# A change to a kernel

A Trainium2 kernel in Tile for eight cores. Each change is traced through the code before it is run; then its result is given, and at the end why.

## The inputs

From the reference program:

~~~python
D_MODEL = 1024
BATCH = 1
SEQ = 2048
DEPTH = 1
N_META = 16
HEAD_DIM = 64
N_HEADS = D_MODEL // HEAD_DIM
N_KV_HEADS = N_HEADS // 4
GQA_GROUP = N_HEADS // N_KV_HEADS
WINDOW = 128
ATTN_BLOCK = 128
ROPE_THETA = 500000.0
ROPE_DIM = HEAD_DIM // 4
ML_HEADS = 4
ML_V_DIM = D_MODEL // ML_HEADS
ML_QK_DIM = ML_V_DIM // 2
ML_CHUNK = 64
CONV_WIDTH = 4
RMS_EPS = 1e-6
LN_EPS = 1e-6
NEG_BIG = -1e30
ATTN_WIDTH = N_HEADS * HEAD_DIM
KV_WIDTH = N_KV_HEADS * HEAD_DIM
ML_QK_WIDTH = ML_HEADS * ML_QK_DIM
ML_WIDTH = ML_HEADS * ML_V_DIM
SPLIT_SIZES = (ATTN_WIDTH, KV_WIDTH, KV_WIDTH, ATTN_WIDTH,
               2 * ML_QK_WIDTH, ML_WIDTH, ML_HEADS, ML_HEADS, ML_WIDTH, ML_WIDTH,
               D_MODEL, D_MODEL)
IN_WIDTH = sum(SPLIT_SIZES)
SPLIT_POINTS = tuple(int(c) for c in np.cumsum(SPLIT_SIZES)[:-1])
kernel_name = "hybrid_swa_sink_mlstm_gated_merge"
_drawn_inputs = setup_float32
def setup_float32(seed: int = 0) -> dict:
    key = jax.random.key(0)
    ks = jax.random.split(key, 16)
    nrm = jax.random.normal
    x = nrm(ks[0], (BATCH, SEQ, D_MODEL), jnp.float32)
    meta_tokens = nrm(ks[1], (N_META, D_MODEL), jnp.float32)
    norm_pre = 1.0 + 0.01 * nrm(ks[2], (DEPTH, D_MODEL), jnp.float32)
    w_in = nrm(ks[3], (DEPTH, D_MODEL, IN_WIDTH), jnp.float32) * D_MODEL ** -0.5
    attn_sinks = 0.5 * nrm(ks[4], (DEPTH, N_HEADS), jnp.float32)
    conv_w = nrm(ks[5], (DEPTH, CONV_WIDTH, 2 * ML_QK_WIDTH), jnp.float32) * CONV_WIDTH ** -0.5
    conv_b = 0.01 * nrm(ks[6], (DEPTH, 2 * ML_QK_WIDTH), jnp.float32)
    i_bias = 0.1 * nrm(ks[7], (DEPTH, ML_HEADS), jnp.float32)
    f_bias = 3.0 + 3.0 * jax.random.uniform(ks[8], (DEPTH, ML_HEADS), jnp.float32)
    mlstm_gate_bias = jnp.concatenate([i_bias, f_bias], axis=-1)
    mlstm_head_norm = 1.0 + 0.01 * nrm(ks[9], (DEPTH, ML_WIDTH), jnp.float32)
    w_attn_out = nrm(ks[10], (DEPTH, ATTN_WIDTH, D_MODEL), jnp.float32) * ATTN_WIDTH ** -0.5
    w_mlstm_out = nrm(ks[11], (DEPTH, ML_WIDTH, D_MODEL), jnp.float32) * ML_WIDTH ** -0.5
    w_out = nrm(ks[12], (DEPTH, D_MODEL, D_MODEL), jnp.float32) * D_MODEL ** -0.5
    norm_post = 1.0 + 0.01 * nrm(ks[13], (DEPTH, D_MODEL), jnp.float32)
    return {"x": x, "meta_tokens": meta_tokens, "norm_pre": norm_pre, "w_in": w_in,
            "attn_sinks": attn_sinks, "conv_w": conv_w, "conv_b": conv_b,
            "mlstm_gate_bias": mlstm_gate_bias, "mlstm_head_norm": mlstm_head_norm,
            "w_attn_out": w_attn_out, "w_mlstm_out": w_mlstm_out, "w_out": w_out,
            "norm_post": norm_post}
def setup_float32(seed=0):
    import zlib
    import numpy as np
    out = dict(_drawn_inputs(seed))
    spreads = {}
    factors = {'norm_pre': 3.849,
     'attn_sinks': 64.0,
     'conv_b': 64.0,
     'mlstm_head_norm': 51.111,
     'norm_post': 43.069}
    for name, (base, spread) in spreads.items():
        noise = np.random.default_rng([zlib.crc32(name.encode()), seed]).standard_normal(out[name].shape)
        drawn = base * np.exp(spread * noise) if base else spread * noise
        out[name] = __import__('jax').numpy.asarray(drawn.astype(out[name].dtype))
    for name, factor in factors.items():
        out[name] = (out[name] * factor).astype(out[name].dtype)
    return out
def setup_inputs():
    return {k: jnp.asarray(v).astype(jnp.bfloat16) for k, v in setup_float32(0).items()}
~~~

## The kernel

This version passes the check below. Parts that the changes do not touch are left out, as marked.

~~~python
import contextlib
import numpy as np
import ml_dtypes
from concourse import bass, mybir
from concourse.libnrt import PhysicalAddress, get_dma_mask_from_physical, logical_to_physical_core_id
BF = mybir.dt.bfloat16
F32 = mybir.dt.float32
AF = mybir.ActivationFunctionType
ALU = mybir.AluOpType
AX = mybir.AxisListType
NPBF = ml_dtypes.bfloat16
D = 1024
NT = 400
M0, H0, O0 = 125, 141, 144
# ... lines 15 to 18 left out
GROUPS = [list(range(8))]
HV = 129
# ... lines 21 to 23 left out
WB = (272, 275)
def input_shard_spec():
    return {}
def _tables():
    inv = (500000.0 ** (-np.arange(0, 16, 2, dtype=np.float32) / np.float32(16))).astype(np.float32)
    pc = np.zeros((8, 128, 2 * NT + WB[0] + WB[1]), np.float32)
    pc[:, :, 0:NT] = 1.0
# ... lines 31 to 34 left out
    for c in range(8):
# ... lines 36 to 39 left out
        for h in range(2):
            for half in range(2):
                r = h * 64 + half * 8
                pc[c, r : r + 8, 0:NT] = np.cos(ang)
                pc[c, r : r + 8, NT : 2 * NT] = np.sin(ang)
# ... lines 45 to 47 left out
        pc[c, :, o : o + 125] = m0[:, 0:125]
        pc[c, :, o + 141 : o + 272] = m0[:, 125:256]
        o += WB[0]
        pc[c, :, o + 16 : o + 19] = NEG
        pc[c, :, o + 19 : o + 275] = m1
# ... lines 53 to 59 left out
    cf = np.concatenate([np.eye(128), trin], axis=1).astype(np.float32)
    sc = np.zeros((8, 128, 8), np.float32)
    for c in range(8):
        sc[c, :, 0] = 1.0 if c == 0 else 0.0
        sc[c, :, 1] = 0.0 if c == 0 else 1.0
        sc[c, :, 2 + c // 2] = 1.0
    sel4 = np.zeros((4, 4 * 128), np.float32)
    for h in range(4):
        sel4[h, h * 128 : (h + 1) * 128] = 1.0
    return pc, cb, cf, sc, sel4
def _route(arm, rank):
    phys = logical_to_physical_core_id(arm.logical - arm.logical % 8 + rank, arm.node_id_4)
    pa = PhysicalAddress.from_phys(phys, node_id=arm.node_id_4)
    return pa, get_dma_mask_from_physical(arm.pa.phys, phys)
def kernel(tc, ins, outs):
    nc = tc.nc
    V, S, G, T = nc.vector, nc.scalar, nc.gpsimd, nc.tensor
    out = outs[0]
    x = ins["x"]
    w_in = ins["w_in"]
    meta = ins["meta_tokens"]
    pc_np, cb_np, cf_np, sc_np, sel4_np = _tables()
    t_pc = nc.inline_tensor(pc_np.astype(NPBF), name="t_pc")
    t_cb = nc.inline_tensor(cb_np.astype(NPBF), name="t_cb")
    t_cf = nc.inline_tensor(cf_np, name="t_cf")
    t_sc = nc.inline_tensor(sc_np, name="t_sc")
    t_sel4 = nc.inline_tensor(sel4_np, name="t_sel4")
    pid = nc.sync.partition_id()
    with contextlib.ExitStack() as st:
        cst = st.enter_context(tc.tile_pool(name="cst", bufs=1))
        act = st.enter_context(tc.tile_pool(name="act", bufs=1))
# ... lines 91 to 131 stand in the diff
        nc.sync.dma_start(
# ... lines 133 to 141 stand in the diff
        gpost = cst.tile([128, D], BF, name="gpost")
        wz = wk.tile([128, 512], BF, name="wz", tag="junk")
        V.memset(wz[:], 0.0)
# ... lines 145 to 158 stand in the diff
        gpre, ghead, cvb, cvw = prm[:, 0:8], prm[:, 8:16], prm[:, 16:24], prm[:, 24:56]
        uT = act.tile([128, 8, NT], BF, name="uT")
        def norm_tile(xt, n, col, on_act):
            ss = wk.tile([128, 1], F32, name="ss")
            junk = wk.tile([128, D], BF, name="junk", tag="junk")
            if on_act:
                S.activation(junk[:n], xt[:n], AF.Square, accum_out=ss[:n])
# ... lines 166 to 173 stand in the diff
            for k in range(8):
                T.transpose(pt[:, k, 0:n], xs[:n, k * 128 : (k + 1) * 128], idb[0:n, 0:n])
            return pt
        def put_uT(pt, n, col):
# ... lines 178 to 189 stand in the diff
        cvqb = cst.tile([128, 4], F32, name="cvqb")
        V.tensor_scalar(cvqb[:], prm[:, 16:20], SQ, None, ALU.mult)
        cvqw = cst.tile([128, 4, 4], F32, name="cvqw")
        V.tensor_scalar(cvqw[:], prm[:, 24:56].rearrange("p (i a) -> p i a", a=8)[:, :, 0:4], SQ, None, ALU.mult)
        gbf = cst.tile([36, 1], F32, name="gbf")
        V.tensor_copy(gbf[:], gb[:])
        hb = wk.tile([128, 8, 3], F32, name="hb")
        V.tensor_scalar(hb[:], uT[:, :, H0:O0], sc[:, 1:2], None, ALU.mult)
        V.scalar_tensor_tensor(uT[:, :, H0:O0], uT[:, :, H0 - 3 : H0], sc[:, 0:1], hb[:], ALU.mult, ALU.add)
        def projT(ps, w, lsl, c0, n):
            for k in range(8):
                T.matmul(ps, w[:, k, lsl], uT[:, k, c0 : c0 + n], start=(k == 0), stop=(k == 7))
        def projN(ps, t0, tn, w, csl):
            for k in range(8):
                T.matmul(ps, uT[:, k, t0 : t0 + tn], w[:, k, csl], start=(k == 0), stop=(k == 7))
        vx = act.tile([128, 2, 4, 2, 130], BF, name="vx")
        V.memset(vx[:, :, :, :, 128:130], 1.0)
        wg = cst.tile([128, 8, 36], BF, name="wg36")
# ... lines 208 to 210 left out
        def put_v(ci, w):
            for ti in range(2):
                ps = pmm.tile([128, 512], F32, name="ps", tag="mm")
                projN(ps[:], O0 + 128 * ti, 128, w, slice(0, 512))
                S.copy(
                    vx[:, ti, 2 * ci : 2 * ci + 2, :, 0:128], ps[:].rearrange("p (h u v) -> p h u v", h=2, u=2)
                )
        psg = pmm.tile([36, NK], F32, name="psg", tag="mm")
        projT(psg[:], wg, slice(0, 36), M0, NK)
# ... lines 220 to 222 left out
        for h in range(4):
            ps = pmm.tile([128, 512], F32, name="ps", tag="mm")
            projT(ps[:, 0:NK], wmk, slice(h * 128, (h + 1) * 128), M0, NK)
            S.copy(rawk[:, h, 3:278], ps[:, 0:NK])
# ... lines 227 to 229 left out
        psm = pmm.tile([128, 512], F32, name="ps", tag="mm")
        projN(psm[0:16, 0:128], M0, 16, wmvs, slice(0, 128))
        S.copy(vms[:, 0:128], psm[0:16, 0:128])
        rows = act.tile([4, 5, NK], F32, name="rows", tag="gB")
        li, fr, fa, lf, arow = (rows[:, i, :] for i in range(5))
        V.tensor_scalar(li, psg[0:4], gbf[0:4], None, ALU.add)
        V.tensor_scalar(fr, psg[32:36], gbf[32:36], None, ALU.add)
        V.scalar_tensor_tensor(fa, fr, -1.0, fr, ALU.mult, ALU.max)
        S.activation(fa, fa, AF.Exp, scale=-1.0)
        S.activation(fa, fa, AF.Ln, bias=1.0)
# ... lines 240 to 242 left out
        onesr = cst.tile([4, 256], F32, name="onesr")
        V.memset(onesr[:], 1.0)
        brow = act.tile([4, NK], F32, name="brow")
        crow = act.tile([4, NK], F32, name="crow")
        for c0, n in ((0, 16), (19, 256)):
            sl = slice(c0, c0 + n)
            V.tensor_tensor_scan(brow[:, sl], onesr[:, 0:n], lf[:, sl], 0.0, ALU.mult, ALU.add)
            V.tensor_tensor(arow[:, sl], li[:, sl], brow[:, sl], ALU.subtract)
            V.tensor_tensor_scan(crow[:, sl], arow[:, sl], arow[:, sl], -3.0e38, ALU.max, ALU.max)
# ... lines 252 to 258 stand in the diff
        V.tensor_copy(cols[:, 0:2, :], pcol[:, 0:2, :])
        V.tensor_copy(cols[0:16, 2, :], pcol[0:16, 2, :])
        dg = act.tile([4, 16], F32, name="dg")
        V.tensor_scalar(dg[:, 0:4], idf[0:4, 0:4], crow[:, 274:275], None, ALU.mult)
# ... lines 263 to 269 stand in the diff
        wst = act.tile([128, 3, 4], F32, name="wst")
        for ti in range(2):
            V.tensor_tensor(wst[:, ti, :], cols[:, ti, 0:4], AB[:, 0:4], ALU.subtract)
        V.tensor_tensor(wst[0:16, 2, :], cols[0:16, 2, 0:4], AB[0:16, 8:12], ALU.subtract)
        S.activation(wst[:, 0:2, :], wst[:, 0:2, :], AF.Exp)
        S.activation(wst[0:16, 2, :], wst[0:16, 2, :], AF.Exp)
        V.tensor_tensor(wst[0:16, 2, :], wst[0:16, 2, :], sc[0:16, 2:6], ALU.mult)
        m0a = act.tile([128, 4], F32, name="m0a")
        V.tensor_tensor(m0a[:], AB[:, 8:12], AB[:, 12:16], ALU.add)
        V.tensor_tensor(m0a[:], m0a[:], sc[:, 2:6], ALU.mult)
        Mc = act.tile([128, 9], F32, name="Mc")
        V.tensor_reduce(Mc[:, 0:1], m0a[:], AX.X, ALU.add)
        kT = act.tile([128, 4, NK], BF, name="kT")
        cw = cvw.rearrange("p (i a) -> p i a", a=8)
        for h in range(4):
            acc = wk.tile([128, NK], F32, name="acc", tag="acc")
            acc2 = wk.tile([128, NK], F32, name="acc2", tag="acc2")
            G.tensor_scalar(
                acc[:], rawk[:, h, 0:275], cw[:, 0, 4 + h : 5 + h], cvb[:, 4 + h : 5 + h], ALU.mult, ALU.add
            )
            V.scalar_tensor_tensor(acc2[:], rawk[:, h, 1:276], cw[:, 1, 4 + h : 5 + h], acc[:], ALU.mult, ALU.add)
            V.scalar_tensor_tensor(acc[:], rawk[:, h, 2:277], cw[:, 2, 4 + h : 5 + h], acc2[:], ALU.mult, ALU.add)
            V.scalar_tensor_tensor(acc2[:], rawk[:, h, 3:278], cw[:, 3, 4 + h : 5 + h], acc[:], ALU.mult, ALU.add)
            th = wk.tile([128, NK], F32, name="th", tag="th")
            S.activation(th[:], acc2[:], AF.Tanh, scale=0.5)
            V.scalar_tensor_tensor(kT[:, h, :], th[:], 1.0, acc2[:], ALU.add, ALU.mult)
        kw = act.tile([128, 3, 4, 128], BF, name="kw", tag="kw")
        for ti, (c0, n) in enumerate(((19, 128), (147, 128), (0, 16))):
            pk = ptp.tile([128, 4, 128], BF, name="pk", tag="tp")
            for h in range(4):
                T.transpose(pk[:n, h, :], kT[:, h, c0 : c0 + n], idb)
            V.tensor_tensor(
                kw[:n, ti], pk[:n], wst[:n, ti, :].unsqueeze(2).to_broadcast([n, 4, 128]), ALU.mult
            )
        pay = act.tile([128, 8, P1], BF, name="pay", tag="pay")
# ... lines 305 to 317 stand in the diff
        S.copy(Cs[:, 0, :], pmt[:])
        got = act.tile([128, 8, P1], BF, name="got")
        with tc.collective(replica_groups=GROUPS, shared_outs=[got[:]], sems=1) as cc:
            (recv,) = cc.sems
            inc = cc.remote_dma_broadcast_einops(got[:], pay[:], remote_sem=recv, rearrange="R P S F -> S P R F")
            cc.wait_inc(recv, inc, acquire=[got[:]])
        wkv = load_w(w_in, C_AK, 512, "wkv")
        nc.sync.dma_start(out=pcb[:], in_=t_pc[bass.ds(pid, 1), :, :].rearrange("a p f -> (a p) f"))
        kr = act.tile([128, 4, NT], BF, name="kr")
        def rope(dsts, src, cs, ncol):
            pr = pmm.tile([128, 512], F32, name="pr", tag="mm")
            T.matmul(pr[:, 0:ncol], rot, src, start=True, stop=True)
            tmp = wk.tile([128, NT], BF, name="rtmp", tag="rtmp")
            V.tensor_tensor(tmp[:, 0:ncol], pr[:, 0:ncol], sinb[:, cs : cs + ncol], ALU.mult)
            tmc = wk.tile([128, NT], BF, name="rtmc", tag="rtmc")
            G.tensor_tensor(tmc[:, 0:ncol], src, cosb[:, cs : cs + ncol], ALU.mult)
            for dst, rs_ in dsts:
                V.tensor_tensor(dst, tmc[rs_, 0:ncol], tmp[rs_, 0:ncol], ALU.add)
        lo, hi = slice(0, 64), slice(64, 128)
        for g2 in range(2):
            ps = pmm.tile([128, 512], F32, name="ps", tag="mm")
            projT(ps[:, 0:NT], wkv, slice(g2 * 128, (g2 + 1) * 128), 0, NT)
            ks = wk.tile([128, NT], BF, name="ks", tag="ks")
            S.copy(ks[:], ps[:, 0:NT])
            ge, go = 2 * g2, 2 * g2 + 1
# ... lines 343 to 354 stand in the diff
        for hd in range(4):
            i = hd % 2
            S.copy(
                vaB[32 * hd : 32 * hd + 19, :, hd // 2, i * 64 : i * 64 + 64],
                psM[0:19, 0:256].rearrange("p (g d) -> p g d", g=4),
            )
        wq = [load_w(w_in, C_AQ + 512 * i, 512, f"wq{i}") for i in range(2)]
        qr = act.tile([128, 8, 256], BF, name="qr", tag="gA")
        for ct in range(8):
            ps = pmm.tile([128, 512], F32, name="ps", tag="mm")
            projT(ps[:, 0:256], wq[ct // 4], slice((ct % 4) * 128, (ct % 4 + 1) * 128), O0, 256)
            qs = wk.tile([128, 256], BF, name="qs", tag="qs")
            S.copy(qs[:], ps[:, 0:256])
            rope([(qr[:, ct, :], slice(0, 128))], qs[:], O0, 256)
        azs = act.tile([128, 8, 256], BF, name="azs", tag="gB")
        def silu2(dst, ps, n):
            th = wk.tile([128, 256], BF, name="thz", tag="thz")
            S.activation(th[:, 0:n], ps, AF.Tanh, scale=0.5)
            V.scalar_tensor_tensor(dst, th[:, 0:n], 1.0, ps, ALU.add, ALU.mult)
        waz = [load_w(w_in, C_AZ + 512 * i, 512, f"waz{i}") for i in range(2)]
        for ct in range(8):
            ps = pmm.tile([128, 512], F32, name="ps", tag="mm")
            projT(ps[:, 0:256], waz[ct // 4], slice((ct % 4) * 128, (ct % 4 + 1) * 128), O0, 256)
            silu2(azs[:, ct, :], ps[:, 0:256], 256)
        gotf = got[:].rearrange("p r f -> p (r f)").bitcast(F32).rearrange("p (r f) -> p r f", r=8)
        gA, gB = gotf[:, :, 65], gotf[:, :, 66]
        V.tensor_tensor_scan(Mc[:, 1:9], gA, gB, Mc[:, 0:1], ALU.max, ALU.add)
# ... lines 382 to 386 left out
        S.activation(w12[:], w12[:], AF.Exp)
# ... lines 388 to 391 left out
        for j in range(7):
            G.tensor_scalar(Cs[:, j + 1, :], got[:, j, 0:HV], w12[:, 1, j : j + 1], None, ALU.mult)
            V.scalar_tensor_tensor(
                Cs[:, j + 1, :], Cs[:, j, :], w12[:, 0, j : j + 1], Cs[:, j + 1, :], ALU.mult, ALU.add
            )
        S.copy(snd[:, :, 0:HV], Cs[:])
        cin = act.tile([128, 8, P2], BF, name="cin")
        with tc.collective(replica_groups=GROUPS, shared_outs=[cin[:]], sems=1) as cc:
            (recv,) = cc.sems
            inc = cc.remote_dma_broadcast_einops(cin[:], snd[:], remote_sem=recv, rearrange="R P S F -> S P R F")
            cc.wait_inc(recv, inc, acquire=[cin[:]])
        cinf = cin[:].rearrange("p r f -> p (r f)").bitcast(F32).rearrange("p (h u f) -> p h u f", h=4, u=2)
        atz = act.tile([128, 8, 256], BF, name="atz")
# ... lines 405 to 477 stand in the diff
            ps = pmm.tile([128, 512], F32, name="ps", tag="mm")
            projT(ps[:, 0:259], wmq, slice(h * 128, (h + 1) * 128), H0, 259)
            rq = wk.tile([128, 259], BF, name="rq", tag="ks")
            S.copy(rq[:], ps[:, 0:259])
            a1 = wk.tile([128, 256], F32, name="a1", tag="acc")
            a2 = wk.tile([128, 256], F32, name="a2", tag="acc2")
            G.tensor_scalar(a1[:], rq[:, 0:256], cvqw[:, 0, h : h + 1], cvqb[:, h : h + 1], ALU.mult, ALU.add)
            V.scalar_tensor_tensor(a2[:], rq[:, 1:257], cvqw[:, 1, h : h + 1], a1[:], ALU.mult, ALU.add)
            V.scalar_tensor_tensor(a1[:], rq[:, 2:258], cvqw[:, 2, h : h + 1], a2[:], ALU.mult, ALU.add)
            V.scalar_tensor_tensor(a2[:], rq[:, 3:259], cvqw[:, 3, h : h + 1], a1[:], ALU.mult, ALU.add)
            th = wk.tile([128, NK], F32, name="th", tag="th")
            S.activation(th[:, 0:256], a2[:], AF.Tanh, scale=0.5 / SQ)
            V.scalar_tensor_tensor(qT[:, h, :], th[:, 0:256], 1.0, a2[:], ALU.add, ALU.mult)
        def gate(c0, name):
            tg = act.tile([128, 2, D], BF, name=name)
            for ci in range(2):
                w = load_w(w_in, c0 + 512 * ci, 512, f"w_{name}{ci}")
                for t in range(2):
                    ps = pmm.tile([128, 512], F32, name="ps", tag="mm")
                    projN(ps[:], O0 + 128 * t, 128, w, slice(0, 512))
                    S.activation(tg[:, t, ci * 512 : (ci + 1) * 512], ps[:], AF.Tanh, scale=0.5)
            return tg
        to = gate(C_MO, "to")
        mzs = act.tile([128, 8, 256], BF, name="mzs")
        wmz = [load_w(w_in, C_MZ + 512 * i, 512, f"wmz{i}") for i in range(2)]
        for ct in range(8):
            ps = pmm.tile([128, 512], F32, name="ps", tag="mm")
            projT(ps[:, 0:256], wmz[ct // 4], slice((ct % 4) * 128, (ct % 4 + 1) * 128), O0, 256)
            silu2(mzs[:, ct, :], ps[:, 0:256], 256)
            G.tensor_scalar(mzs[:, ct, :], mzs[:, ct, :], ghead[:, ct : ct + 1], None, ALU.mult)
        tga = gate(C_GA, "tga")
        tgm = gate(C_GM, "tgm")
        m_in = cinf[:, :, 0, 65]
        fl = act.tile([128, 2, 4], F32, name="fl")
        V.tensor_tensor(fl[:], cols[:, 0:2, 64:68], m_in.unsqueeze(1).to_broadcast([128, 2, 4]), ALU.max)
        V.tensor_tensor(fl[:], fl[:], cols[:, 0:2, 32:36], ALU.add)
        V.tensor_scalar(fl[:], fl[:], -1.0, 80.0, ALU.mult, ALU.min)
        S.activation(fl[:], fl[:], AF.Exp)
# ... lines 516 to 522 stand in the diff
            wi = wk.tile([128, 256], BF, name="wi", tag="qs")
            S.activation(wi[:], g0[:, h, :], AF.Exp, bias=mi, scale=-1.0)
            V.tensor_tensor(qw[:, h, :], qT[:, h, :], wi[:], ALU.mult)
        hmz = act.tile([128, 8, 256], BF, name="hmz")
        d8 = act.tile([128, 2, 4], F32, name="d8")
        mv = act.tile([128, 2, 4, 2], F32, name="mv")
        for t in range(2):
            ts_ = slice(t * 128, (t + 1) * 128)
            z4 = act.tile([128, 4, 256], BF, name=f"z4{t}", tag=("pay", "raw")[t])
            for h in range(4):
                sT = []
                for s_ in range(t + 1):
                    a_s = cols[:, s_, h : h + 1]
                    ga_ = wk.tile([128, 128], F32, name="ga_", tag="ga")
                    if s_ == t:
                        V.scalar_tensor_tensor(ga_[:], g0[:, h, ts_], a_s, trin, ALU.max, ALU.add)
                    else:
# ... lines 540 to 553 stand in the diff
                pn2 = pn[:].rearrange("p (u v) -> p u v", u=2)
                S.activation(d8[:, t, h : h + 1], pn[:, 128:129], AF.Abs)
                V.scalar_tensor_tensor(
                    z4[:, h, :].rearrange("p (u v) -> p u v", u=2),
                    to[:, t, h * 256 : (h + 1) * 256].rearrange("p (u v) -> p u v", u=2),
                    1.0, pn2[:, :, 0:128], ALU.add, ALU.mult,
                )
# ... lines 561 to 565 left out
            V.reciprocal(r[:], d8[:, t])
# ... lines 567 to 569 left out
            V.tensor_scalar(vr[:], vr[:], 4e-6, None, ALU.add)
            rs4 = wk.tile([128, 4], F32, name="rs4", tag="rs4")
            G.tensor_tensor(rs4[:], vr[:], mhalf[:, 0:4], ALU.pow)
            V.tensor_tensor(rs4[:], rs4[:], r[:], ALU.mult)
            hn = wk.tile([128, D], BF, name="hn", tag="xs")
# ... lines 575 to 579 left out
            ph = ptp.tile([128, 8, 128], BF, name="ph", tag="tp")
            for ct in range(8):
                T.transpose(ph[:, ct, :], hn[:, ct * 128 : (ct + 1) * 128], idb)
            V.tensor_tensor(hmz[:, :, ts_], ph[:], mzs[:, :, ts_], ALU.mult)
        nc.sync.dma_start(out=gpost[:], in_=ins["norm_post"][0, :].partition_broadcast(128))
        m1 = act.tile([128, 2, D], BF, name="m1", tag="gB")
        def ynat(src, w, t):
            ps = pmm.tile([128, 512], F32, name="ps", tag="mm")
            for k in range(8):
                T.matmul(ps[:], src[:, k, t * 128 : (t + 1) * 128], w[:, k, :], start=(k == 0), stop=(k == 7))
            return ps
        for half in range(2):
            w = load_w(ins["w_attn_out"], 512 * half, 512, f"wao{half}")
            for t in range(2):
                ps = ynat(atz, w, t)
                hs = slice(half * 512, (half + 1) * 512)
                V.scalar_tensor_tensor(m1[:, t, hs], tga[:, t, hs], 1.0, ps[:], ALU.add, ALU.mult)
# ... lines 597 to 606 stand in the diff
                hs = slice(half * 512, (half + 1) * 512)
                ps = ynat(hmz, wym[half], t)
                tm = wk.tile([128, 512], BF, name="tm", tag="tm")
                V.scalar_tensor_tensor(tm[:], tgm[:, t, hs], 1.0, ps[:], ALU.add, ALU.mult)
                V.tensor_tensor(tm[:], tm[:], m1[:, t, hs], ALU.add)
# ... lines 612 to 659 stand in the diff
~~~

## The check

Each version is built for the chip and then run in the instruction-level simulator with its race detector on. The run must end, and the outputs must be finite and agree with the reference within bounds. A version can fail by a data race, a semaphore race, a deadlock, NaN or inf, wrong values, a read of memory that it has not written, or a refusal by the build. The simulator fills memory that was never written with NaN and refuses most reads of bytes that still belong to an earlier tile. Tile gives a tile its slot at its first write; tiles of one tag take their slots in the order in which the code first writes them, while other ready work may be reordered; a deadlock over slots is found when the kernel is built.

## Change 1, to the kernel above

~~~diff
--- before.py
+++ after.py
@@ -91,41 +91,42 @@
         big = st.enter_context(tc.tile_pool(name="big", bufs=1))
         wp = st.enter_context(tc.tile_pool(name="wp", bufs=5))
         wk = st.enter_context(tc.tile_pool(name="wk", bufs=2))
-        pmm = st.enter_context(tc.tile_pool(name="pmm", bufs=3, space=bass.MemoryType.PSUM))
-        pat = st.enter_context(tc.tile_pool(name="pat", bufs=3, space=bass.MemoryType.PSUM))
+        pmm = st.enter_context(tc.tile_pool(name="pmm", bufs=2, space=bass.MemoryType.PSUM))
+        pS = st.enter_context(tc.tile_pool(name="pS", bufs=2, space=bass.MemoryType.PSUM))
+        pO = st.enter_context(tc.tile_pool(name="pO", bufs=2, space=bass.MemoryType.PSUM))
         ptp = st.enter_context(tc.tile_pool(name="ptp", bufs=2, space=bass.MemoryType.PSUM))
         xo = [act.tile([128, D], BF, name=f"xo{t}") for t in range(2)]
-        xh = act.tile([128, D], BF, name="xh", tag="ot0")
-        xm = act.tile([16, D], BF, name="xm", tag="ot1")
+        xh = act.tile([128, D], BF, name="xh", tag="xh")
+        xm = act.tile([16, D], BF, name="xm", tag="xm")
         pb = ((pid * 2 + 15) % 16) * 128
         cb = cst.tile([128, 256], BF, name="cb")
         idb, rot = cb[:, 0:128], cb[:, 128:256]
         cf = cst.tile([128, 256], F32, name="cf")
         idf, trin = cf[:, 0:128], cf[:, 128:256]
         sc = cst.tile([128, 8], F32, name="sc")
+        par = cst.tile([56, 128], BF, name="par")
+        gb = cst.tile([36, 1], BF, name="gb")
+        V.memset(gb[:], 0.0)
         nc.sync.dma_start(out=xo[0][:], in_=x[0, bass.ds(pid * 256, 128), :])
         nc.sync.dma_start(out=xo[1][:], in_=x[0, bass.ds(pid * 256 + 128, 128), :])
         nc.scalar.dma_start(out=cb[:], in_=t_cb[:, :])
+        G.dma_start(out=par[0:8, :], in_=ins["norm_pre"][0, :].rearrange("(a b) -> a b", b=128))
+        G.dma_start(out=par[24:56, :], in_=ins["conv_w"][0, :, :].rearrange("i (a b) -> (i a) b", b=128))
         nc.sync.dma_start(out=xh[0:125, :], in_=x[0, bass.ds(pb, 125), :])
         nc.scalar.dma_start(out=xh[125:128, :], in_=meta[0:3, :])
+        nc.scalar.dma_start(out=par[8:16, :], in_=ins["mlstm_head_norm"][0, :].rearrange("(a b) -> a b", b=128))
         nc.sync.dma_start(out=xm[13:16, :], in_=x[0, bass.ds(pb + 125, 3), :])
         nc.scalar.dma_start(out=xm[0:13, :], in_=meta[3:16, :])
-        par = cst.tile([56, 128], BF, name="par")
-        G.dma_start(out=par[0:8, :], in_=ins["norm_pre"][0, :].rearrange("(a b) -> a b", b=128))
-        G.dma_start(out=par[8:16, :], in_=ins["mlstm_head_norm"][0, :].rearrange("(a b) -> a b", b=128))
-        G.dma_start(out=par[16:24, :], in_=ins["conv_b"][0, :].rearrange("(a b) -> a b", b=128))
-        G.dma_start(out=par[24:56, :], in_=ins["conv_w"][0, :, :].rearrange("i (a b) -> (i a) b", b=128))
-        gb = cst.tile([36, 1], BF, name="gb")
-        V.memset(gb[:], 0.0)
-        G.dma_start(out=gb[0:4, :], in_=ins["mlstm_gate_bias"][0, 0:4].unsqueeze(1))
-        G.dma_start(out=gb[32:36, :], in_=ins["mlstm_gate_bias"][0, 4:8].unsqueeze(1))
-        G.dma_start(out=cf[:], in_=t_cf[:, :])
+        nc.scalar.dma_start(out=par[16:24, :], in_=ins["conv_b"][0, :].rearrange("(a b) -> a b", b=128))
+        nc.scalar.dma_start(out=gb[0:4, :], in_=ins["mlstm_gate_bias"][0, 0:4].unsqueeze(1))
+        nc.scalar.dma_start(out=gb[32:36, :], in_=ins["mlstm_gate_bias"][0, 4:8].unsqueeze(1))
+        nc.sync.dma_start(out=sc[:], in_=t_sc[bass.ds(pid, 1), :, :].rearrange("a p f -> (a p) f"))
         def load_w(src, c0, n, name):
             w = wp.tile([128, 8, n], BF, name=name, tag="w")
             nc.sync.dma_start(out=w[:], in_=src[0, :, c0 : c0 + n].rearrange("(k p) c -> p k c", p=128))
             return w
         wmv1 = load_w(w_in, C_MV + 512, 520, "wmv1")
-        nc.sync.dma_start(out=sc[:], in_=t_sc[bass.ds(pid, 1), :, :].rearrange("a p f -> (a p) f"))
+        nc.scalar.dma_start(out=cf[:], in_=t_cf[:, :])
         wmk = load_w(w_in, C_MK, 512, "wmk")
         wmv0 = load_w(w_in, C_MV, 512, "wmv0")
         wmvs = act.tile([128, 8, 128], BF, name="wmvs", tag="gA")
@@ -133,9 +134,9 @@
             out=wmvs[:], in_=w_in[0, :, bass.ds(C_MV + pid * 128, 128)].rearrange("(k p) c -> p k c", p=128)
         )
         sel4 = cst.tile([4, 512], F32, name="sel4")
-        G.dma_start(out=sel4[:], in_=t_sel4[:, :])
+        nc.scalar.dma_start(out=sel4[:], in_=t_sel4[:, :])
         sink = cst.tile([128, 16], BF, name="sink")
-        G.dma_start(out=sink[:], in_=ins["attn_sinks"][0, :].partition_broadcast(128))
+        nc.scalar.dma_start(out=sink[:], in_=ins["attn_sinks"][0, :].partition_broadcast(128))
         pcb = cst.tile([128, 2 * NT + WB[0] + WB[1]], BF, name="pcb")
         cosb, sinb = pcb[:, 0:NT], pcb[:, NT : 2 * NT]
         masks = (pcb[:, 2 * NT : 2 * NT + WB[0]], pcb[:, 2 * NT + WB[0] :])
@@ -145,14 +146,12 @@
         onec = cst.tile([128, 1], F32, name="onec")
         V.memset(onec[:], 1.0)
         lnw = wk.tile([128, 1], F32, name="lnw", tag="rs")
-        S.activation(lnw[:], onec[:], AF.Ln)
+        S.activation(lnw[:], onec[:], AF.Exp)
         pw = pmm.tile([128, 512], F32, name="pw", tag="mm")
         for _ in range(9):
             T.matmul(pw[:], wz[:, 0:128], wz[:], start=True, stop=True)
         mhalf = cst.tile([128, 4], F32, name="mhalf")
         V.memset(mhalf[:], -0.5)
-        epsr = cst.tile([128, 1], F32, name="epsr")
-        V.memset(epsr[:], 1e-6)
         ones_c = cst.tile([4, 128], F32, name="ones_c")
         V.memset(ones_c[:], 1.0)
         prm = cst.tile([128, 56], F32, name="prm")
@@ -166,8 +165,8 @@
             else:
                 V.scalar_tensor_tensor(junk[:n], xt[:n], 1.0, xt[:n], ALU.mult, ALU.mult, accum_out=ss[:n])
             rs = wk.tile([128, 1], F32, name="rs")
-            S.activation(rs[:n], ss[:n], AF.Ln, bias=epsr[:n], scale=1.0 / D)
-            S.activation(rs[:n], rs[:n], AF.Exp, scale=-0.5)
+            V.tensor_scalar(ss[:n], ss[:n], 1.0 / D, 1e-6, ALU.mult, ALU.add)
+            G.tensor_tensor(rs[:n], ss[:n], mhalf[:n, 0:1], ALU.pow)
             xs = wk.tile([128, D], BF, name="xs", tag="xs")
             V.tensor_scalar(xs[:n], xt[:n], rs[:n], None, ALU.mult)
             pt = ptp.tile([128, 8, 128], BF, name="pt", tag="tp")
@@ -178,12 +177,12 @@
             V.tensor_tensor(
                 uT[:, :, col : col + n], pt[:, :, 0:n], gpre.unsqueeze(2).to_broadcast([128, 8, n]), ALU.mult
             )
-        pt0 = norm_tile(xo[0], 128, O0, True)
-        pp = pat.tile([128, 56], BF, name="pp", tag="at")
+        pt0 = norm_tile(xo[0], 128, O0, False)
+        pp = pO.tile([128, 56], BF, name="pp", tag="o")
         T.transpose(pp[:], par[:], idb[0:56, 0:56])
         V.tensor_copy(prm[:], pp[:])
         put_uT(pt0, 128, O0)
-        put_uT(norm_tile(xo[1], 128, O0 + 128, False), 128, O0 + 128)
+        put_uT(norm_tile(xo[1], 128, O0 + 128, True), 128, O0 + 128)
         put_uT(norm_tile(xh, 128, 0, True), 128, 0)
         put_uT(norm_tile(xm, 16, 128, True), 16, 128)
         SQ = 0.25 * 128.0**-0.5
@@ -252,7 +251,7 @@
             V.tensor_copy(R3[0:4, sl], arow[:, sl])
             V.tensor_copy(R3[32:36, sl], brow[:, sl])
             V.tensor_copy(R3[64:68, sl], crow[:, sl])
-        pcol = pat.tile([128, 3, 68], F32, name="pcol", tag="at")
+        pcol = pO.tile([128, 3, 68], F32, name="pcol", tag="o")
         for ti, (t0, tn) in enumerate(((19, 128), (147, 128), (0, 16))):
             T.transpose(pcol[:tn, ti, :], R3[:, t0 : t0 + tn], idf[0:68, 0:68])
         cols = act.tile([128, 3, 68], F32, name="cols")
@@ -263,7 +262,7 @@
         V.tensor_scalar(dg[:, 4:8], idf[0:4, 0:4], brow[:, 274:275], None, ALU.mult)
         V.tensor_scalar(dg[:, 8:12], idf[0:4, 0:4], crow[:, 15:16], 0.0, ALU.mult, ALU.max)
         V.tensor_scalar(dg[:, 12:16], idf[0:4, 0:4], brow[:, 15:16], None, ALU.mult)
-        pab = pat.tile([128, 16], F32, name="pab", tag="at")
+        pab = pO.tile([128, 16], F32, name="pab", tag="o")
         T.matmul(pab[:], ones_c[:], dg[:], start=True, stop=True)
         AB = act.tile([128, 16], F32, name="AB")
         V.tensor_copy(AB[:], pab[:])
@@ -305,13 +304,13 @@
         payf = pay[:].rearrange("p r f -> p (r f)").bitcast(F32).rearrange("p (h u f) -> p h u f", h=4, u=2)
         V.memset(payf[:, :, :, 64:65], 0.0)
         for h in range(4):
-            pc = pat.tile([128, 2 * HV], F32, name="pc", tag="at")
+            pc = pO.tile([128, 2 * HV], F32, name="pc", tag="o")
             for ti in range(2):
                 T.matmul(pc[:], kw[:, ti, h, :], vx[:, ti, h, :, 0:HV], start=(ti == 0), stop=(ti == 1))
             S.copy(pay[:, 2 * h : 2 * h + 2, 0:HV], pc[:].rearrange("p (u v) -> p u v", u=2))
         for u in range(2):
             V.tensor_copy(payf[:, :, u, 65:67], AB[:, 0:8].rearrange("p (a h) -> p h a", a=2))
-        pmt = pat.tile([128, HV], F32, name="pmt", tag="at")
+        pmt = pO.tile([128, HV], F32, name="pmt", tag="o")
         for h in range(4):
             T.matmul(pmt[:], kw[0:16, 2, h, :], vms[:, 0:HV], start=(h == 0), stop=(h == 3))
         Cs = act.tile([128, 8, HV], F32, name="Cs", tag="Cs")
@@ -343,12 +342,12 @@
             rope([(kr[lo, ge, :], lo), (kr[hi, go, :], hi)], ks[:], 0, NT)
             V.tensor_copy(kr[hi, ge, :], kr[lo, ge, :])
             V.tensor_copy(kr[lo, go, :], kr[hi, go, :])
-        va = act.tile([128, 3, 256], BF, name="va")
+        va = act.tile([128, 3, 256], BF, name="va", tag="xm")
         for ti, (t0, tn) in enumerate(((0, 125), (O0, 128), (O0 + 128, 128))):
             ps = pmm.tile([128, 512], F32, name="ps", tag="mm")
             projN(ps[:tn, 0:256], t0, tn, wkv, slice(256, 512))
             S.copy(va[:tn, ti, :], ps[:tn, 0:256])
-        vaB = act.tile([128, 4, 2, 128], BF, name="vaB")
+        vaB = act.tile([128, 4, 2, 128], BF, name="vaB", tag="xh")
         G.memset(vaB[:], 0.0)
         psM = pmm.tile([128, 512], F32, name="ps", tag="mm")
         projN(psM[0:19, 0:256], M0, 19, wkv, slice(256, 512))
@@ -405,73 +404,81 @@
         pMs = [act.tile([128, 4, 32], BF, name=f"pM{i}") for i in range(2)]
         for i in range(2):
             V.memset(pMs[i][:], 0.0)
-        for b in range(2):
+        def att_scores(b, g):
             W = WB[b]
             k0 = 0 if b == 0 else M0
             bs = slice(b * 128, (b + 1) * 128)
+            sm = wk.tile([128, 4, 276], F32, name="sm", tag="sm")
+            mx = wk.tile([128, 4], F32, name="mx", tag="mx")
+            for hd in range(4):
+                ct = 2 * g + hd // 2
+                hs_ = slice((hd % 2) * 64, (hd % 2) * 64 + 64)
+                pss = pS.tile([128, 275], F32, name="pss", tag="s")
+                T.matmul(pss[:, 0:W], qr[hs_, ct, bs], kr[hs_, g, k0 : k0 + W], start=True, stop=True)
+                V.tensor_tensor_reduce(
+                    sm[:, hd, 0:W], pss[:, 0:W], masks[b], 1.0, -3.0e38, ALU.add, ALU.max, mx[:, hd : hd + 1]
+                )
+            nm = wk.tile([128, 4], F32, name="nm", tag="nm")
+            sk = sink[:, 4 * g : 4 * g + 4]
+            V.scalar_tensor_tensor(nm[:], mx[:], 0.125, sk, ALU.mult, ALU.max)
+            V.tensor_scalar(nm[:], nm[:], -1.0, None, ALU.mult)
+            es = wk.tile([128, 4], F32, name="es", tag="es")
+            V.tensor_tensor(es[:], sk, nm[:], ALU.add)
+            return sm, nm, es
+        def att_rest(b, g, sm, nm, es):
+            W = WB[b]
+            bs = slice(b * 128, (b + 1) * 128)
             chunks = ((125, 0, 0), (128, 144, 1)) if b == 0 else ((128, 19, 1), (128, 147, 2))
             mo = 125 if b == 0 else 0
-            for g in range(4):
-                sm = wk.tile([128, 4, 276], F32, name="sm", tag="sm")
-                mx = wk.tile([128, 4], F32, name="mx", tag="mx")
+            den = wk.tile([128, 4], F32, name="den", tag="den")
+            p = wk.tile([128, 4, 276], BF, name="p", tag="p")
+            S.activation(es[:], es[:], AF.Exp)
+            for hd in range(4):
+                S.activation(
+                    p[:, hd, 0:W], sm[:, hd, 0:W], AF.Exp, bias=nm[:, hd : hd + 1], scale=0.125,
+                    accum_out=den[:, hd : hd + 1],
+                )
+            V.tensor_tensor(den[:], den[:], es[:], ALU.add)
+            rd = wk.tile([128, 4], F32, name="rd", tag="rd")
+            V.reciprocal(rd[:], den[:])
+            pM = pMs[g % 2]
+            V.tensor_tensor(
+                pM[:, :, 0:19], p[:, :, mo : mo + 19], rd[:].unsqueeze(2).to_broadcast([128, 4, 19]), ALU.mult
+            )
+            for hd in range(4):
+                V.tensor_scalar(p[:, hd, 0:W], p[:, hd, 0:W], rd[:, hd : hd + 1], None, ALU.mult)
+            pT = wk.tile([128, 9, 128], BF, name="pT", tag="pT")
+            for kt, (n, c0, _) in enumerate(chunks):
+                pl = ptp.tile([128, 8, 128], BF, name="pl", tag="tp")
+                j = 0
+                if kt == 0:
+                    T.transpose(pl[:, 0, :], pM[:].rearrange("p h m -> p (h m)"), idb)
+                    j = 1
                 for hd in range(4):
-                    ct = 2 * g + hd // 2
-                    hs_ = slice((hd % 2) * 64, (hd % 2) * 64 + 64)
-                    pss = pat.tile([128, 275], F32, name="pss", tag="at")
+                    T.transpose(pl[:, j + hd, :], p[:, hd, c0 : c0 + 128], idb)
+                if kt == 0:
+                    V.tensor_copy(pT[:, 0:5], pl[:, 0:5])
+                else:
+                    S.copy(pT[:, 5:9], pl[:, 0:4])
+            po = pO.tile([128, 2, 128], F32, name="po", tag="o")
+            vs = slice(g * 64, g * 64 + 64)
+            for kt, (n, _, tv) in enumerate(chunks):
+                for i in range(2):
                     T.matmul(
-                        pss[:, 0:W], qr[hs_, ct, bs], kr[hs_, g, k0 : k0 + W], start=True, stop=True
+                        po[i * 64 : i * 64 + 64], va[0:n, tv, vs], pT[0:n, 1 + 4 * kt + i : 5 + 4 * kt : 2, :],
+                        start=(kt == 0), stop=(kt == 1),
                     )
-                    V.tensor_tensor_reduce(
-                        sm[:, hd, 0:W], pss[:, 0:W], masks[b], 1.0, -3.0e38, ALU.add, ALU.max, mx[:, hd : hd + 1]
-                    )
-                nm = wk.tile([128, 4], F32, name="nm", tag="nm")
-                sk = sink[:, 4 * g : 4 * g + 4]
-                V.scalar_tensor_tensor(nm[:], mx[:], 0.125, sk, ALU.mult, ALU.max)
-                V.tensor_scalar(nm[:], nm[:], -1.0, None, ALU.mult)
-                es = wk.tile([128, 4], F32, name="es", tag="es")
-                V.tensor_tensor(es[:], sk, nm[:], ALU.add)
-                S.activation(es[:], es[:], AF.Exp)
-                den = wk.tile([128, 4], F32, name="den", tag="den")
-                p = wk.tile([128, 4, 276], BF, name="p", tag="p")
-                for hd in range(4):
-                    S.activation(
-                        p[:, hd, 0:W], sm[:, hd, 0:W], AF.Exp, bias=nm[:, hd : hd + 1], scale=0.125,
-                        accum_out=den[:, hd : hd + 1],
-                    )
-                V.tensor_tensor(den[:], den[:], es[:], ALU.add)
-                rd = wk.tile([128, 4], F32, name="rd", tag="rd")
-                V.reciprocal(rd[:], den[:])
-                pM = pMs[g % 2]
-                V.tensor_tensor(
-                    pM[:, :, 0:19], p[:, :, mo : mo + 19], rd[:].unsqueeze(2).to_broadcast([128, 4, 19]), ALU.mult
-                )
-                for hd in range(4):
-                    V.tensor_scalar(p[:, hd, 0:W], p[:, hd, 0:W], rd[:, hd : hd + 1], None, ALU.mult)
-                pT = wk.tile([128, 2, 4, 128], BF, name="pT", tag="pT")
-                pl = ptp.tile([128, 2, 4, 128], BF, name="pl", tag="tp")
-                pm_ = pat.tile([128, 128], BF, name="pm_", tag="at")
-                T.transpose(pm_[:], pM[:].rearrange("p h m -> p (h m)"), idb)
-                pMT = wk.tile([128, 128], BF, name="pMT", tag="pMT")
-                V.tensor_copy(pMT[:], pm_[:])
-                for kt, (n, c0, _) in enumerate(chunks):
-                    for hd in range(4):
-                        T.transpose(pl[0:n, kt, hd, :], p[:, hd, c0 : c0 + n], idb)
-                    if kt == 0:
-                        V.tensor_copy(pT[0:n, kt], pl[0:n, kt])
-                    else:
-                        S.copy(pT[0:n, kt], pl[0:n, kt])
-                po = pat.tile([128, 2, 128], F32, name="po", tag="at")
-                vs = slice(g * 64, g * 64 + 64)
-                for kt, (n, _, tv) in enumerate(chunks):
-                    for i in range(2):
-                        T.matmul(
-                            po[i * 64 : i * 64 + 64], va[0:n, tv, vs], pT[0:n, kt, i:4:2, :],
-                            start=(kt == 0), stop=(kt == 1),
-                        )
-                    if kt == 0:
-                        for c in range(2):
-                            T.matmul(po[:, c, :], vaB[:, g, c, :], pMT[:], start=False, stop=False)
-                V.tensor_tensor(atz[:, 2 * g : 2 * g + 2, bs], po[:], azs[:, 2 * g : 2 * g + 2, bs], ALU.mult)
+                if kt == 0:
+                    for c in range(2):
+                        T.matmul(po[:, c, :], vaB[:, g, c, :], pT[:, 0, :], start=False, stop=False)
+            V.tensor_tensor(atz[:, 2 * g : 2 * g + 2, bs], po[:], azs[:, 2 * g : 2 * g + 2, bs], ALU.mult)
+        its = [(b, g) for b in range(2) for g in range(4)]
+        nxt = att_scores(*its[0])
+        for n_, it in enumerate(its):
+            cur = nxt
+            if n_ + 1 < len(its):
+                nxt = att_scores(*its[n_ + 1])
+            att_rest(*it, *cur)
         wmq = load_w(w_in, C_MQ, 512, "wmq")
         qT = act.tile([128, 4, 256], BF, name="qT")
         for h in range(4):
@@ -516,7 +523,7 @@
         g0 = act.tile([128, 4, 256], F32, name="g0", tag="gA")
         qw = act.tile([128, 4, 256], BF, name="qw", tag="kw")
         for h in range(4):
-            rb = pat.tile([128, 256], F32, name="rb", tag="at")
+            rb = pS.tile([128, 256], F32, name="rb", tag="s")
             T.matmul(rb[:], sel4[:, h * 128 : (h + 1) * 128], crow[:, 19:275], start=True, stop=True)
             mi = m_in[:, h : h + 1]
             V.tensor_scalar(g0[:, h, :], rb[:], mi, None, ALU.max)
@@ -540,14 +547,14 @@
                         V.tensor_scalar(ga_[:], g0[:, h, ts_], a_s, None, ALU.max)
                     dT = wk.tile([128, 128], BF, name="dT", tag="dT")
                     S.activation(dT[:], ga_[:], AF.Exp, bias=a_s, scale=-1.0)
-                    pq = pat.tile([128, 128], F32, name="pq", tag="at")
+                    pq = pS.tile([128, 128], F32, name="pq", tag="s")
                     T.matmul(
                         pq[:], kT[:, h, 19 + 128 * s_ : 147 + 128 * s_], qT[:, h, ts_], start=True, stop=True
                     )
                     sm_ = wk.tile([128, 128], BF, name=f"sT{s_}", tag=f"sT{s_}")
                     V.tensor_tensor(sm_[:], pq[:], dT[:], ALU.mult)
                     sT.append(sm_)
-                pn = pat.tile([128, 2 * HV], F32, name="pn", tag="at")
+                pn = pO.tile([128, 2 * HV], F32, name="pn", tag="o")
                 T.matmul(pn[:], qw[:, h, ts_], cin[:, 2 * h : 2 * h + 2, 0:HV], start=True, stop=False)
                 for s_ in range(t + 1):
                     T.matmul(pn[:], sT[s_][:], vx[:, s_, h, :, 0:HV], start=False, stop=(s_ == t))
@@ -597,10 +604,8 @@
         wym = [load_w(ins["w_mlstm_out"], 512 * i, 512, f"wym{i}") for i in range(2)]
         wo = [load_w(ins["w_out"], 512 * i, 512, f"wout{i}") for i in range(2)]
         mgT = act.tile([128, 8, 256], BF, name="mgT", tag="Cs")
-        allo = [big.tile([128, 7, D], BF, name=f"allo{t}") for t in range(2)]
-        for t in range(2):
-            G.memset(allo[t][:], 0.0)
-        def finish_tile(t):
+        allo = [big.tile([128, 7, n], BF, name=f"allo{i}") for i, n in enumerate((D, 512, 512))]
+        def finish_mm(t):
             ts_ = slice(t * 128, (t + 1) * 128)
             pg = ptp.tile([128, 8, 128], BF, name="pg", tag="tp")
             for half in range(2):
@@ -612,48 +617,60 @@
                 for c in range(4):
                     T.transpose(pg[:, half * 4 + c, :], tm[:, c * 128 : (c + 1) * 128], idb)
                 S.copy(mgT[:, half * 4 : half * 4 + 4, ts_], pg[:, half * 4 : half * 4 + 4, :])
+            return [ynat(mgT, wo[half], t) for half in range(2)]
+        def finish_norm(t, pys):
             ssp = wk.tile([128, 2], F32, name="ssp", tag="ssp")
-            pys = []
+            ygs = []
             for half in range(2):
-                py = ynat(mgT, wo[half], t)
+                hs = slice(half * 512, (half + 1) * 512)
                 jk = wk.tile([128, 512], BF, name="jk", tag="junk")
-                S.activation(jk[:], py[:], AF.Square, accum_out=ssp[:, half : half + 1])
-                pys.append(py)
+                S.activation(jk[:], pys[half][:], AF.Square, accum_out=ssp[:, half : half + 1])
+                yg = wk.tile([128, 512], F32, name="yg", tag="xs")
+                V.tensor_tensor(yg[:], pys[half][:], gpost[:, hs], ALU.mult)
+                ygs.append(yg)
             s1 = wk.tile([128, 1], F32, name="s1", tag="s1")
             V.tensor_tensor(s1[:], ssp[:, 0:1], ssp[:, 1:2], ALU.add)
             V.tensor_scalar(s1[:], s1[:], 1.0 / D, 16e-6, ALU.mult, ALU.add)
             rp = wk.tile([128, 1], F32, name="rp", tag="rp")
             G.tensor_tensor(rp[:], s1[:], mhalf[:, 0:1], ALU.pow)
-            ot = act.tile([128, D], BF, name=f"ot{t}", tag=f"ot{t}")
-            yg0 = wk.tile([128, 512], F32, name="yg0", tag="xs")
-            yg1 = wk.tile([128, 512], F32, name="yg1", tag="pT")
-            S.activation(yg1[:], pys[1][:], AF.Copy, scale=rp[:])
-            V.scalar_tensor_tensor(yg0[:], pys[0][:], rp[:], gpost[:, 0:512], ALU.mult, ALU.mult)
-            V.tensor_tensor(ot[:, 0:512], yg0[:], xo[t][:, 0:512], ALU.add)
-            V.tensor_tensor(yg1[:], yg1[:], gpost[:, 512:1024], ALU.mult)
-            V.tensor_tensor(ot[:, 512:1024], yg1[:], xo[t][:, 512:1024], ALU.add)
-            return ot
+            ots = [act.tile([128, 512], BF, name=f"ot{t}{half}", tag=f"ot{t}{half}") for half in range(2)]
+            ya = wk.tile([128, 512], BF, name="ya", tag="tm")
+            S.activation(ya[:], ygs[1][:], AF.Copy, scale=rp[:])
+            V.scalar_tensor_tensor(ots[0][:], ygs[0][:], rp[:], xo[t][:, 0:512], ALU.mult, ALU.add)
+            V.tensor_tensor(ots[1][:], ya[:], xo[t][:, 512:1024], ALU.add)
+            return ots
         outv = out[0].rearrange("(r t p) f -> t p r f", r=8, t=2, p=128)
-        ots = [finish_tile(t) for t in range(2)]
-        with tc.collective(replica_groups=GROUPS, shared_outs=[a[:] for a in allo], sems=2) as cc:
-            for arm in tc.SwitchCoreId([mybir.EngineType.Pool], n=128):
-                rank = arm.logical % 8
-                if rank:
-                    pa, mask = _route(arm, 0)
-                    for t in range(2):
-                        cc.remote_dma(
-                            allo[t][:, rank - 1, :], ots[t][:], remote_sem=cc.sems[t],
-                            pid=pa.pnc, routing_id=pa.rid, dma_engine_mask=mask,
-                        )
-                else:
-                    cc.wait_entry_barrier(synchronizes=[a[:] for a in allo])
-                    total = 0
-                    base = arm.logical
-                    for r in range(1, 8):
-                        phys = logical_to_physical_core_id(base + r, arm.node_id_4)
-                        total += bin(get_dma_mask_from_physical(phys, arm.pa.phys)).count("1")
-                    for t in range(2):
-                        cc.wait_inc(cc.sems[t], total, acquire=[allo[t][:]])
-        for t in range(2):
-            nc.sync.dma_start(out=outv[t, :, 0, :], in_=ots[t][:])
-            nc.sync.dma_start(out=outv[t, :, 1:8, :], in_=allo[t][:])
+        pys0 = finish_mm(0)
+        ot0 = finish_norm(0, pys0)
+        pys1 = finish_mm(1)
+        with tc.collective(replica_groups=GROUPS, shared_outs=[a[:] for a in allo], sems=3) as cc:
+            def send(parts):
+                for arm in tc.SwitchCoreId([mybir.EngineType.Pool], n=128):
+                    rank = arm.logical % 8
+                    if rank:
+                        pa, mask = _route(arm, 0)
+                        for i, cs, ot in parts:
+                            cc.remote_dma(
+                                allo[i][:, rank - 1, cs], ot[:], remote_sem=cc.sems[i],
+                                pid=pa.pnc, routing_id=pa.rid, dma_engine_mask=mask,
+                            )
+                    else:
+                        cc.wait_entry_barrier(synchronizes=[allo[i][:] for i in sorted({i for i, _, _ in parts})])
+                        for i in sorted({i for i, _, _ in parts}):
+                            total = 0
+                            for r in range(1, 8):
+                                phys = logical_to_physical_core_id(arm.logical + r, arm.node_id_4)
+                                total += bin(get_dma_mask_from_physical(phys, arm.pa.phys)).count("1")
+                            total *= sum(1 for j, _, _ in parts if j == i)
+                            cc.wait_inc(cc.sems[i], total, acquire=[allo[i][:]])
+            c0, c1 = slice(0, 512), slice(512, 1024)
+            send([(0, c0, ot0[0]), (0, c1, ot0[1])])
+            for half in range(2):
+                nc.sync.dma_start(out=outv[0, :, 0, half * 512 : half * 512 + 512], in_=ot0[half][:])
+            nc.sync.dma_start(out=outv[0, :, 1:8, :], in_=allo[0][:])
+            ot1 = finish_norm(1, pys1)
+            send([(1, c0, ot1[0]), (2, c0, ot1[1])])
+            for half in range(2):
+                cs = slice(half * 512, half * 512 + 512)
+                nc.scalar.dma_start(out=outv[1, :, 0, cs], in_=ot1[half][:])
+                nc.sync.dma_start(out=outv[1, :, 1:8, cs], in_=allo[1 + half][:])
~~~

### Trace

1. Hunks in order.
- 91: `pmm` 3→2 bufs; `pat` split into `pS`, `pO` (2 each); `xh`, `xm` get own tags; loads reordered and moved between queues.
- 133: `sel4`, `sink` move to the ACT queue.
- 145, 166: `lnw` uses Exp; `epsr` removed; `rs` from V `tensor_scalar` plus G `pow` with `mhalf`.
- 178 to 305: `pp`, `pcol`, `pab`, `pc`, `pmt` move to tag "o"; `on_act` swapped for `xo[0]`, `xo[1]`.
- 343: `va` takes tag "xm", `vaB` tag "xh".
- 405: attention split and software-pipelined; `pT` is [128,9,128]; one `pl` per chunk; transposes are 128 columns wide.
- 516, 540: `rb`, `pq` to "s", `pn` to "o".
- 597, 612: `allo` is three tiles without memset; `finish_mm`/`finish_norm`; three semaphores, two `send` calls.

2. PSUM space. `pmm` 2 + `pS` 2 + `pO` 2 + `ptp` 2 = 8 banks, as 3+3+2 before. `pl` is 8×128×2 = 2048 bytes, `pss` 1100, `po` 1024, `pn` 1032, each within a bank. The total fits.

3. Do two "mm" slots suffice? `psg` is read by `li` and `fr`, which need only `gbf`. While it holds slot A, the `wmk` tiles and `psm` cycle through slot B, each freed by its `S.copy`. In `rope`, `ps` is freed by `S.copy(ks...)` and `pr` by the V multiply with `sinb`. In `finish_mm(0)` the two `ynat(hmz...)` tiles are freed by `tm`; then `pys0` holds both slots. Their readers, Square and `yg`, are in `finish_norm(0)`, written before `finish_mm(1)`, and depend on nothing later. `pys1` is read in `finish_norm(1)` inside the collective; no "mm" tile follows it. No cycle forms in the printed lines.

4. Moved loads. All have equal source and destination dtype (`par`, `gb`, `sink` BF; `cf`, `sel4` F32), so the SP and ACT queues are legal; the Trainium skill, "DMA: Bandwidth & Descriptors", ties only casts and accumulation to GpSimd. `par` rows 0:8, 8:16, 16:24, 24:56 are all written. `V.memset(gb[:], 0.0)` stays ahead of both `gb` loads, on the same tile, so Tile orders them.

5. Norm. `ss/D + 1e-6` raised to -0.5 equals the old exp(-0.5·ln). `mhalf` is written by `V.memset(mhalf[:], -0.5)` before `norm_tile`; all G operands are in SBUF. `rs` shares its two slots with `lnw`, which has no reader to hold it. The swap of `on_act` picks between two branches that compute the same sum of squares.

6. Tags "xm", "xh" in `act` (bufs=1). `xh` and `xm` are last read in their `norm_tile` calls, long before `va` and `vaB` are written. `va[:125, 0]` is written and read as `va[0:n]` with n=125. `G.memset(vaB[:], 0.0)` covers all of `vaB`, so no byte of `xh` is read through it.

7. Pipelined slots. `sm`, `mx`, `nm`, `es` have two slots. Order: scores(0,0), scores(0,1), rest(0,0), scores(0,2), rest(0,1). Scores(0,2) needs the slot of (0,0), which rest(0,0) frees, and that stands earlier in the code. At the last trip (1,3) nothing new is allocated. At most two are live, which matches `bufs=2`.

8. Which columns of `p` are written? The only writers are `S.activation(p[:, hd, 0:W], ...)` and `V.tensor_scalar(p[:, hd, 0:W], ...)`, with W = 272 for b=0 and 275 for b=1. The new read is `p[:, hd, c0 : c0 + 128]`.
- b=0, kt=0: c0=0, columns 0:128. The old read was 0:125; the three extra columns are below 272 and written.
- b=0, kt=1: c0=144, columns 144:272, ending exactly at W.
- b=1, kt=0: c0=19, columns 19:147.
- b=1, kt=1: c0=147, columns 147:275, ending exactly at W.
Column 275 is never touched. The widened read stays inside written bytes.

9. Do the extra rows reach the result? For b=0, kt=0, rows 125:128 of `pT[:, 1:5]` hold meta-token weights, but the matmul reads `pT[0:n, ...]` with n=125. They enter only through `pM`, columns `mo : mo+19` = 125:144, as before.

10. `pl` and `pT` indices. kt=0: `pl[:,0]` is the `pM` transpose, `pl[:,1:5]` the heads, copied to `pT[:,0:5]`. kt=1: a fresh `pl`, j=0, `pl[:,0:4]` copied to `pT[:,5:9]`. Matmul slices: kt=0, i=0 is 1:5:2 = {1,3}, heads 0,2; i=1 is 2:5:2 = {2,4}, heads 1,3; kt=1 gives 5:9:2 = {5,7} and 6:9:2 = {6,8}. This equals the old `i:4:2`. Each `pl` has one reader engine in its own bank. The `start`/`stop` flags on `po` are unchanged: `start=True` on partitions 0:64 and 64:128 touches different quadrants, and the `vaB` matmuls add onto columns whose bits are set.

11. Tail arithmetic. Old: (py·rp)·gpost + x. New: `yg` = py·gpost, then yg·rp + x. Half 1 passes through bf16 `ya`, one more rounding. Both `yg` are live on tag "xs" with two slots; `hn` is released earlier. `ya` on "tm" is read at once. Square on ACT and `yg` on V read the same PSUM tile from two engines, a pair that Tile serialises by bank, and the old code had ACT and V on `pys[0]` too.

12. Removed `G.memset(allo...)`. Every core runs `dma_start(out=outv[0, :, 1:8, :], in_=allo[0][:])`. The remote writes go only to rank 0: `_route(arm, 0)`. On rank 0, ranks 1 to 7 fill rows 0 to 6: both halves of `allo[0]`, and `c0` of the 512-wide `allo[1]`, `allo[2]`, so all bytes are covered. On ranks 1 to 7 nothing writes `allo` now; the memset was the only writer under that name there. The stores stand outside the `SwitchCoreId` arms, on the SP queue, so those seven cores read 7×1024×2 = 14336 bytes per partition of never-written SBUF from `allo[0]`, then `allo[1]`, `allo[2]`. In the passing version they read zeros. `got` and `cin` differ: the broadcast writes them on every core. The read happens on every schedule.

13. Semaphores. For i=0, `total` is the engine count times 2 parts, met only when all 14 transfers land; i=1 and i=2 use one part each on their own semaphore. No count can be met by another stream. `wait_entry_barrier` now appears twice in one collective, and compute lies between the sends; the Trainium skill does not say whether a second entry wait is refused or hangs. It comes after the first `allo[0]` store in program order.

14. The writer of `R3` (before line 252) and `snd` are left out and unchanged. New SBUF: `xh`/`xm` tags absorb `va`, `vaB`; four 1 KiB `ot` tiles replace two of 2 KiB; `allo` totals 28672 bytes as before; `pT` grows 256 bytes per slot while `pMT` goes. Growth is not positive overall.

15. Weighing. Steps 2 to 11 close. The certain finding is step 12: ranks 1 to 7 store `allo` tiles that no instruction writes on those cores. That is a read of unwritten memory; should the simulator only carry the NaN fill along, it would reach those cores' outputs instead, or go unchecked if only rank 0's output counts. The repeated entry barrier of step 13 is possible only, and at run time comes later. The forecast is a read of memory never written, at `in_=allo[0][:]` on a core other than rank 0.

Verdict before the run: it reads memory that it has not written, or goes out of bounds (chance of passing: 36 in 100).

### Result

The version read memory that it had not written, or went out of bounds.

~~~text
concourse.bass_interp.WorkerFailure: Worker process crashed during simulation: 4 (exit code 1), 7 (exit code 1)
Worker 4 raised RuntimeError: Attempt to read data for sbuf tensor allo0_1976 (id: 311) accessed memory that's uninitialized
(The other workers' errors are in this exception's `raised`, and on stderr.)
~~~

## Trying a fix

Step 12 found this fault: workers 4 and 7 crashed, and worker 4's message names `allo0_1976`, the tile `allo[0]` read by `in_=allo[0][:]`. The repair must write all three tiles on every core before the collective, so the memset returns over the new list.

~~~diff
--- before.py
+++ after.py
@@ -606,4 +606,6 @@
         mgT = act.tile([128, 8, 256], BF, name="mgT", tag="Cs")
         allo = [big.tile([128, 7, n], BF, name=f"allo{i}") for i, n in enumerate((D, 512, 512))]
+        for a in allo:
+            G.memset(a[:], 0.0)
         def finish_mm(t):
             ts_ = slice(t * 128, (t + 1) * 128)
~~~

The three memsets cover every byte that the stores read on ranks 1 to 7, and `shared_outs` names all three tiles, so they precede the entry signals as in the passing version. The space stays at 28672 bytes per partition. The open risk is the second `wait_entry_barrier` on rank 0, which the crash may have hidden, as well as any race of the second `send`. A pass is more likely than not. Chance of passing: 77 in 100.

The patched version passed the check.

The pass confirms that the memsets end the refused read, and that the second `wait_entry_barrier` and `send` pass the check; the patched version was not run on a chip. The patch only quiets the check: ranks 1 to 7 still store filler rows, now zeros, and the removal of the memset is given up. "must write all three tiles on every core" is false: rank 0's tiles are filled remotely before its stores read them. By the code, keeping the stores of `allo` to rank 0 would also end the refused read; no such version was run.

## Why change 1 failed

The rule comes from the message: a `dma_start` that reads SBUF bytes never written on that core is refused. In the kernel before the change the memset over `allo` protected the same stores on every rank.

By the code, rank 0's rows are all filled by the remote writes, and the other ranks' rows 1:8 are filler in both passing versions, so only the checker objects; a chip was not run.

The trace in hindsight. Step 12 decided it. Step 14 is false in "Growth is not positive overall". In `act`, tags "xm" (2048) and "xh" (2048) are new, `va` (1536) and `vaB` (2048) lose their own slots, and `ot` stays 4096: +512 bytes. `pT` gains 2×256 and `pMT` frees 2×256, so the net is +512 bytes per partition, less the one-element `epsr` tile that the change removes.

The message settles step 15's doubt: the read is refused, not carried as NaN. Step 14 is also loose in calling the writers of `R3` and `snd` left out: the three `V.tensor_copy(R3[...])` lines and `S.copy(snd[:, :, 0:HV], Cs[:])` are printed. The lines that allocate the two tiles, and any further writers, are left out, and there the step rests on lines not shown.

To carry over. When a memset is removed from a buffer that remote DMAs fill, check each rank separately: if the sends target one rank while the store of that buffer runs on all cores, the other ranks read bytes nothing wrote.
